# A change to a kernel

A Trainium2 kernel in Tile. Each change is traced through the code before it is run; then its result is given, and at the end why.

## The inputs

From the reference program:

~~~python
D_MODEL = 1024
BATCH = 1
SEQ = 1024
DEPTH = 1
N_META = 16
CHUNK = 64
META_PAD = (-N_META) % CHUNK
GLA_H = 4
GLA_DK = D_MODEL // 2 // GLA_H
GLA_DV = D_MODEL // GLA_H
GLA_LR = 16
GLA_TAU = 16.0
ML_H = 4
ML_DK = D_MODEL // 2 // ML_H
ML_DV = D_MODEL // ML_H
ML_CONV = 4
ML_F_BIAS = 3.0
D_FF = ((8 * D_MODEL // 3) + 127) // 128 * 128
FFN_CONV = 3
EPS = 1e-6
GLA_QK = GLA_H * GLA_DK
GLA_V = GLA_H * GLA_DV
ML_QK = ML_H * ML_DK
ML_V = ML_H * ML_DV
IN_SIZES = (GLA_QK, GLA_QK, GLA_V, GLA_V, GLA_LR,
            ML_QK, ML_QK, ML_V, ML_V, ML_H, ML_H,
            D_MODEL, D_MODEL)
N_IN = sum(IN_SIZES)
kernel_name = 'hybrid_gla_mlstm_convffn_meta'
_drawn_inputs = setup_inputs
def setup_inputs(seed: int = 0) -> dict:
    key = jax.random.key(seed)
    ks = jax.random.split(key, 24)
    nrm = lambda k, shape, s: jax.random.normal(k, shape, jnp.float32) * s
    f_off = sum(IN_SIZES[:10])
    b_in = nrm(ks[4], (DEPTH, N_IN), 0.02)
    b_in = b_in.at[:, f_off:f_off + ML_H].add(ML_F_BIAS)
    return {
        'x': jax.random.normal(ks[0], (BATCH, SEQ, D_MODEL), jnp.float32),
        'meta': nrm(ks[1], (N_META, D_MODEL), 1.0),
        'norm_mix': 1.0 + nrm(ks[2], (DEPTH, D_MODEL), 0.02),
        'w_in': nrm(ks[3], (DEPTH, D_MODEL, N_IN), D_MODEL ** -0.5),
        'b_in': b_in,
        'gla_w_gate': nrm(ks[5], (DEPTH, GLA_LR, GLA_QK), GLA_LR ** -0.5),
        'gla_b_gate': nrm(ks[6], (DEPTH, GLA_QK), 0.02),
        'gla_norm': 1.0 + nrm(ks[7], (DEPTH, GLA_DV), 0.02),
        'ml_conv_w': nrm(ks[8], (DEPTH, ML_CONV, 2 * ML_QK), ML_CONV ** -0.5),
        'ml_conv_b': nrm(ks[9], (DEPTH, 2 * ML_QK), 0.02),
        'ml_norm': 1.0 + nrm(ks[10], (DEPTH, ML_V), 0.02),
        'w_branch_gla': nrm(ks[11], (DEPTH, GLA_V, D_MODEL), GLA_V ** -0.5),
        'w_branch_ml': nrm(ks[12], (DEPTH, ML_V, D_MODEL), ML_V ** -0.5),
        'w_out': nrm(ks[13], (DEPTH, D_MODEL, D_MODEL), D_MODEL ** -0.5),
        'norm_ffn': 1.0 + nrm(ks[14], (DEPTH, D_MODEL), 0.02),
        'ffn_w_up': nrm(ks[15], (DEPTH, D_MODEL, 2 * D_FF), D_MODEL ** -0.5),
        'ffn_conv_w': nrm(ks[16], (DEPTH, FFN_CONV, 2 * D_FF), FFN_CONV ** -0.5),
        'ffn_conv_b': nrm(ks[17], (DEPTH, 2 * D_FF), 0.02),
        'ffn_w_down': nrm(ks[18], (DEPTH, D_FF, D_MODEL), D_FF ** -0.5),
        'norm_final': 1.0 + nrm(ks[19], (D_MODEL,), 0.02),
    }
def setup_inputs(seed=0):
    import zlib
    import numpy as np
    out = dict(_drawn_inputs(seed))
    spreads = {}
    factors = {'norm_mix': 3.16,
     'gla_b_gate': 8.0,
     'gla_norm': 8.0,
     'ml_conv_b': 64.0,
     'ml_norm': 64.0,
     'norm_ffn': 11.501,
     'ffn_conv_b': 11.531,
     'norm_final': 8.065}
    for name, (base, spread) in spreads.items():
        noise = np.random.default_rng([zlib.crc32(name.encode()), seed]).standard_normal(out[name].shape)
        drawn = base * np.exp(spread * noise) if base else spread * noise
        out[name] = __import__('jax').numpy.asarray(drawn.astype(out[name].dtype))
    for name, factor in factors.items():
        out[name] = (out[name] * factor).astype(out[name].dtype)
    return out
~~~

## The kernel

This version passes the check below. Parts that the changes do not touch are left out, as marked.

~~~python
from contextlib import ExitStack, nullcontext
from itertools import islice
import concourse.bass as bass
import concourse.tile as tile
from concourse import mybir
from concourse._compat import with_exitstack
from concourse.masks import make_identity
F32 = mybir.dt.float32
F32R = mybir.dt.float32r
U8 = mybir.dt.uint8
AF = mybir.ActivationFunctionType
OP = mybir.AluOpType
PSUM = bass.MemoryType.PSUM
DRAM = bass.MemoryType.DRAM
P = 128
D = 1024
NM = 16
SEQ = 1024
T = NM + SEQ
NK = D // P
NP = SEQ + 2
# ... lines 22 to 26 left out
NJ = FF // P
# ... lines 28 to 37 left out
def hybrid_kernel(ctx, tc, x, meta, norm_mix, w_in, b_in, gla_w_gate, gla_b_gate, gla_norm,
# ... lines 39 to 52 left out
    wp = wctx.enter_context(tc.tile_pool(name="wp", bufs=3))
# ... lines 54 to 107 left out
    def prep(src, shape, name):
        if name == "gk1":
            raw = hd.tile([P, T], F32, name="wr_" + name, tag="raw", bufs=1)[:, :NK * P].rearrange(
                "p (k n) -> p k n", n=P)
        else:
            raw = wp.tile(shape, F32, name="wr_" + name, tag="wr", bufs=2)
        nc.sync.dma_start(raw, src)
        wH = wp.tile(shape, F32R, name="wH_" + name, tag="wH")
        wL = wp.tile(shape, F32R, name="wL_" + name, tag="wL")
        with tc.issue_after(held[0]) if held else nullcontext():
            copied[:] = [nc.scalar.activation(wH, raw, AF.Copy).ins]
            parted[:] = [nc.vector.tensor_tensor(wL, raw, wH.bitcast(F32), OP.subtract).ins]
        return wH, wL
# ... lines 121 to 123 left out
    def prep_small():
        raw = wp.tile([P, T], F32, name="wr_lr", tag="gst", bufs=1)[:, :NK * 24].rearrange("p (k n) -> p k n", k=NK)
        at = 0
        for p0, off, n in SMALL:
            nc.sync.dma_start(raw[:, :, at:at + n], w_in[:, off:off + n].rearrange("(k p) n -> p k n", p=P))
            h = lr2[:, :, p0:p0 + n]
            nc.scalar.activation(h, raw[:, :, at:at + n], AF.Copy)
            nc.vector.tensor_tensor(lr2[:, :, 64 + p0:64 + p0 + n], raw[:, :, at:at + n], h.bitcast(F32), OP.subtract)
            at += n
    def small_proj():
        U.get(uk["lr"])
# ... lines 135 to 137 left out
        for t0, n in TH_ALL:
            pt = ps.tile([P, 512], F32, name=f"plr{t0}", tag="pj", bufs=3)
            for k in range(NK):
                first, both = (xL, 64), (xH, P)
                for j, (x, m) in enumerate((both, first) if k < NK - 1 else (first, both)):
# ... lines 143 to 153 left out
    def pack():
        lrs, K = decay_in[0], NM + 1
        nc.gpsimd.memset(wgp.bitcast(F32), 0.0)
        src = lrs[64:64 + K, :3 * P]
        for p0 in (0, 32):
            nc.scalar.activation(wgp[p0:p0 + K], src, AF.Copy)
        nc.vector.tensor_tensor(wgp[64:64 + K], src, wgp[0:K].bitcast(F32), OP.subtract)
# ... lines 161 to 165 left out
    class Units:
# ... lines 167 to 171 left out
        def get(self, u, ahead=2):
            while self.done <= min(u + ahead, len(self.specs) - 1):
                with hp(PRI_W if self.done > 2 else 1):
                    spec = self.specs[self.done]
                    self.got[self.done] = prep(*spec) if spec else prep_small()
                self.done += 1
            return self.got[u]
    PRI_W, PRI_E, PRI_Q, PRI_D, PRI_N = 2500, 2500, 600, 600, 400
    U = Units()
    def proj_cm(u, thirds, base, evac, bank=None):
        wH, wL = U.get(u, 1 if u > 2 else 0)
        for at, (t0, n) in enumerate(thirds):
            if u > 2 and at == 1:
                U.get(u, 2)
            pt = bank(t0) if bank else ps.tile([P, 512], F32, name=f"pj{u}_{t0}", tag="pj", bufs=3)
            pairs = ((wH, xH), (wH, xL), (wL, xH))
            steps = [(k, pair) for k in range(NK) for pair in pairs]
            if u < 3 and t0 == 0:
                steps = [(k, pair) for pair in pairs for k in range(NK)]
            for i, (k, (a, b)) in enumerate(steps):
# ... lines 192 to 207 left out
    def proj_v(us, bB, vt, vm):
        U.get(us[0])
        U.get(us[1], 1)
        S = []
        for j in range(2):
            pt = ps.tile([P, 512], F32, name=f"pv{us[j]}_t", tag="pj", bufs=3)
            i = 0
            for k in range(NK):
                wH, wL = (w[:, k % 4, P * j:P * (j + 1)] for w in U.got[us[k // 4]])
                for a, b in ((wH, xH), (wL, xH), (wH, xL)):
# ... lines 218 to 242 left out
        for c in range(2, NC):
# ... lines 244 to 246 left out
            for k in range(NK):
                wH, wL = U.got[us[k // 4]]
                for a, b in ((xH, wH), (xH, wL), (xL, wH)):
# ... lines 250 to 259 left out
    def u_cm(w, n0, name):
        return U.add(wsrc(w, 0, NK, n0, P), [P, NK, P], name)
    def u_v(n0, name):
        return [U.add(wsrc(w_in, 4 * g, 4, n0, DV), [P, 4, DV], f"{name}{g}") for g in range(2)]
    uk, uq, uv, ugb = {}, {}, {}, {}
    TAIL, COVER, END = (0, 1, 2), (3, 4), (7,)
    def head_units(s):
# ... lines 267 to 270 left out
        if s == 0:
            uk[1] = u_cm(w_in, O_GK + P, "gk1")
            uk["lr"] = U.add()
# ... lines 274 to 286 left out
        small.append((dst, bass.AP(tensor=ap.tensor, offset=ap.offset + off, ap=[[P, n], [1, P]])))
# ... lines 288 to 368 left out
    def turn_x(i):
        c0 = NM + P * (i - 1)
        for g in range(2):
# ... lines 372 to 375 left out
            with hp(40):
                h4 = xH[:, 4 * g:4 * g + 4, c0:c0 + P]
                rounded = nc.scalar.activation(h4, tp, AF.Copy)
                l4 = xL[:, 4 * g:4 * g + 4, c0:c0 + P]
# ... lines 380 to 392 left out
        pt = ps.tile([P, P], F32, name=f"idle{name}", tag="ot", bufs=2)
        for _ in range(n):
# ... lines 395 to 401 left out
        r1s, _ = stat_x(1)
# ... lines 403 to 417 left out
    with tc.issue_after(loads[1]), tc.issue_after(squared[0]), tc.issue_after(rest[0]):
        U.get(0, 0)
        weighed = parted[0]
    hold(rounded.ins)
    with tc.issue_after(loads[1]), tc.issue_after(rest[0]):
        U.get(1, 0)
# ... lines 424 to 427 left out
    with tc.issue_after(weighed):
# ... lines 429 to 433 left out
        with tc.issue_after(loads[3]), tc.issue_after(squared[0]), tc.issue_after(sized[0]):
            U.get(2, 0)
# ... lines 436 to 446 left out
    with tc.issue_after(last.ins):
# ... lines 448 to 457 left out
        for i, b in enumerate((16, 8, 4, 2, 1)):
            mf = mfs[:, P * (i + 1):P * (i + 2)]
            nb = P // (2 * b)
            for odd in range(2):
                half = mf[:, 64 * odd:64 * odd + 64].rearrange("p (n w) -> p n w", w=b)
                for base, sg in (((P - 1) * odd, -1), (b - 1 - (P - 1) * odd, 1)):
                    masked = nc.gpsimd.affine_select(out=half, in_=half, compare_op=OP.is_ge, fill=0.0, base=base,
# ... lines 465 to 467 left out
    def keep_masks():
        nc.vector.tensor_copy(flip, mfs[:, :P])
        for i, b in enumerate((16, 8, 4, 2, 1)):
# ... lines 471 to 483 left out
    def key_query_proj(s):
        h = s % 4
        hh = heads.setdefault(s, {})
        if s < 4:
# ... lines 488 to 491 left out
            if s == 0:
# ... lines 493 to 497 left out
                for i, _ in enumerate(small_proj()):
# ... lines 499 to 539 left out
    def merge_gate_b(j, bank=None, st=None):
        if st is None:
            st = wp.tile([P, T], F32, name=f"gb{j}", tag="gst", bufs=1)
        yield from proj_cm(ugb[j], TH_POST, T0, lambda p, t0, n: nc.scalar.activation(
            st[:, t0:t0 + n], p, AF.Copy), bank)
        nc.scalar.dma_start(gsc["b"][j], st[:, :NP])
    tsc = [dram.tile([4, P, 4, n], F32, name=f"tsc{n}") for n in (258, 256)]
    def token_sums(k, queue):
# ... lines 548 to 550 left out
        def whole(dst, i, c0):
            nc.gpsimd.tensor_tensor(dst, xH[:, i, c0:c0 + 514].bitcast(F32), xL[:, i, c0:c0 + 514].bitcast(F32), OP.add)
# ... lines 553 to 563 left out
        for i, src in enumerate((b[0], b[1], a[1], a[0])):
            for p in range(2):
                stored = queue.dma_start(tsc[p][i, :, k], src[:, 258 * p:258 * p + 258 - 2 * p])
# ... lines 567 to 569 left out
    half = [(m, c) for m in range(NP2) for c in range(2)]
    def half_load(pool, tag, w=256):
        m, c = half.pop(0)
        if w == 256:
            t = pool.tile([P, T], F32, name=f"ts{m}{c}", tag=tag, bufs=1)[:, :D] if pool else tag
        else:
            c //= w
            t = pool.tile([P, 4 * w], F32, name=f"tq{m}{c}", tag=tag, bufs=1)
        t = t.rearrange("p (i n) -> p i n", i=4)
        for k in range(2):
            nc.gpsimd.dma_start(t[:, 2 * k:2 * k + 2], w_dn[P * (2 * m + k):P * (2 * m + k + 1), :].rearrange(
                "p (i n) -> p i n", i=2)[:, :, w * c:w * c + w])
        return t, m, c, w
    def half_sums(t, m, c, w):
        for o, a, b in ((0, 1, 0), (1, 3, 1), (3, 3, 0), (2, 2, 3)):
            nc.gpsimd.tensor_tensor(t[:, o], t[:, a], t[:, b], OP.subtract)
        for i in range(2):
            nc.gpsimd.dma_start(tdn[i][m][:, :, w * c:w * c + w], t[:, 2 * i:2 * i + 2])
    raw_s = hd.tile([P, T], F32R, name="raw_s", tag="raw", bufs=1)
# ... lines 589 to 640 left out
        for _ in range(5):
# ... lines 642 to 654 left out
                nc.vector.tensor_copy(tcol[:2, 0, 2, :], tq[:2, 1, 2, 0:4])
        yield
    def post(s, oraw, om, sc):
        h = s % 4
        g = "g" if s < 4 else "m"
        after = rooted[0]
        if 4 <= s < 7:
            with tc.issue_after(after.ins):
                after = token_sums(s - 3, nc.gpsimd)
        for c in range(NC):
            o = oraw[c // 4][:, DV * (c % 4):DV * (c % 4 + 1)]
            nc.scalar.activation(o, o, AF.Copy, scale=sc[:, c + 1:c + 2])
        nc.scalar.activation(om, om, AF.Copy, scale=sc[:2, 0:1])
        nc.sync.dma_start(omd[g][h], om)
        for _ in range({3: 2, 6: 3}.get(s, 3)):
            yield
        dst = osc[g][2 * h:2 * h + 2].rearrange("t (q i) n -> i (t q) n", i=32)
        for j in range(2):
            t32 = hd.tile([P, T], F32, name=f"of{s}_{j}", tag="r", bufs=2)[:, :SEQ]
            with tc.issue_after(held[0]) if s > 2 else nullcontext():
# ... lines 675 to 681 stand in the diff
                else:
                    half_sums(*t)
            for a in range(4):
                nc.sync.dma_start(dst[:, :, 256 * a + P * j:256 * a + P * j + P],
                                  t32[32 * a:32 * a + 32].rearrange("p (b n) -> p b n", b=8))
            yield
    vms = [hd.tile([P, DV + 2], F32R, name=f"vm{i}") for i in range(2)]
    K0 = hd.tile([P, P], F32R, name="K0")
    A0 = hd.tile([P, P], F32R, name="A0", tag="wg", bufs=1)
    def stacked(dst, src):
        for p0 in (0, 32):
            nc.scalar.activation(dst[p0:p0 + NM], src, AF.Copy)
        nc.vector.tensor_tensor(dst[64:64 + NM], src, dst[:NM].bitcast(F32), OP.subtract)
    def state(name):
        return hd.tile([P, DV + 1], F32, name=name, tag="S", bufs=4)
    def first_decay():
        la = wtile("la0")
        bc = hd.tile([P, T], F32, name="bc0", tag="bc")
        heads.setdefault(0, {})["decay"] = la, bc
        for t0, n in TH_ALL:
# ... lines 702 to 709 left out
        half = NM + SEQ // 2
        with hp(PRI_E), tc.issue_after(exped.ins), tc.issue_after(lowest.ins):
            for c in (slice(0, half), slice(half, T)):
# ... lines 713 to 715 left out
    def decay(s):
# ... lines 717 to 723 left out
        if s == 3:
            for i, p0 in enumerate((32, 64)):
# ... lines 726 to 728 left out
        for pt, t0, n in pre:
# ... lines 730 to 738 left out
    def gla(s):
# ... lines 740 to 749 left out
        def split_raw(name, raw=raws[0]):
            t = wtile(name, F32R)
            h, l = t[:, :512], t[:, 512:SEQ]
            nc.scalar.activation(h, raw, AF.Copy)
            split_.append(nc.vector.tensor_tensor(l, raw, h.bitcast(F32), OP.subtract).ins)
            return h, l
        def column_sums(pt, hl):
            for i, x in enumerate(hl):
# ... lines 758 to 800 left out
        def level(b, after=None):
# ... lines 802 to 810 left out
            src = [lv(t, b)[:, :, 0, :] for t in (kv, bcv)]
            if b < 32:
                e = pk[:, :512].rearrange("p (i n h w) -> p i n h w", n=64 // b, h=2, w=b)
                pe = [e[:, :, :, 0, :], e[:, :, ::-1, 1, ::-1]]
                src = [[t.rearrange("p (i c n h w) -> p i c n h w", c=2, n=64 // b, h=2, w=b)[:, :, c, :, 0, :]
                        for c in range(2)] for t in (kv, bcv)]
            else:
                pe, src = [pe], [[t] for t in src]
            early = list(zip(pe, *src))
# ... lines 820 to 825 left out
            for eng, (e, k, _) in zip((nc.gpsimd, nc.vector), early):
                eng.tensor_tensor(e, e, k, OP.mult)
# ... lines 828 to 834 left out
        for b in (1, 2, 4, 8, 16, 32, 64):
            if len(made) > (2 if s == 0 else 1):
                c, pk = made.pop(0)
# ... lines 838 to 842 left out
        if len(made) > 2:
            c, pk = made.pop(0)
# ... lines 845 to 852 left out
        c, pk = made.pop(0)
# ... lines 854 to 858 left out
        (_, pk), = made
# ... lines 860 to 949 left out
    def mlstm(s):
# ... lines 951 to 960 left out
        MB = hd.tile([P, T], F32, name=f"MB{s}", tag="raw", bufs=1)
# ... lines 962 to 1069 left out
    def step(gens):
        if gens:
            try:
                next(gens[0])
            except StopIteration:
                gens.pop(0)
# ... lines 1076 to 1084 left out
        for _ in gen:
# ... lines 1086 to 1104 left out
    def product(out, a, b, n, start, stop):
        for k in range(4):
            for j, (x, y) in enumerate(((a[0], b[0]), (a[0], b[1]), (a[1], b[0]))):
# ... lines 1108 to 1110 left out
    def piece(pool, name, p, us_, u2, A, B):
        n = (W0, W1)[p]
        V, X, Y, Z = (pool.tile([P, 512], F32, name=f"{b}{name}_{p}", tag=f"{b}{p}") for b in "VXYZ")
# ... lines 1114 to 1132 left out
        with hp(PRI_E):
            evicted["U"] = nc.scalar.activation(u2, X[:, :n], AF.Copy).ins
# ... lines 1135 to 1138 left out
        prod(Z, "A22", "T4", False, True)
# ... lines 1140 to 1144 left out
    gs = gs_ctx.enter_context(tc.tile_pool(name="gs", bufs=1, side="right", reuse_waits="tile"))
# ... lines 1146 to 1153 left out
    def gate_weights(q):
        rg, ru = (gs.tile([P, NK, P], F32, name=f"gw{i}{q}", tag="wr3") if (2 * q + i) % 3 == 2 else
                  wp.tile([P, NK, P], F32, name=f"gw{i}{q}", tag="wr", bufs=2) for i in range(2))
        for r, g in ((rg, GATES[2 * q]), (ru, GATES[2 * q + 1])):
            nc.sync.dma_start(r, wsrc(w_in, 0, NK, g[0], P))
        def split(src, h, l):
            nc.scalar.activation(h, src, AF.Copy)
            nc.vector.tensor_tensor(l, src, h.bitcast(F32), OP.subtract)
# ... lines 1162 to 1171 left out
        split(rg, *t)
# ... lines 1173 to 1175 left out
        nc.vector.tensor_tensor(s3, rg[:, 0:4], ru[:, 0:4], OP.subtract)
        nc.vector.tensor_tensor(ru[:, 0:4], ru[:, 0:4], ru[:, 4:8], OP.add)
        a["S1"], a["S3"] = halves(place("SA"))
        split(ru[:, 0:4], *a["S1"])
        split(s3, *a["S3"])
        yield
        nc.vector.tensor_tensor(rg[:, 0:4], ru[:, 0:4], rg[:, 0:4], OP.subtract)
        nc.vector.tensor_tensor(rg[:, 4:8], rg[:, 4:8], rg[:, 0:4], OP.subtract)
        t = place("SB")
        split(rg, *t)
        a["S2"], a["S4"] = halves(t)
        yield
        t = gs.tile([P, NK, P], F32R, name=f"gA22{q}", tag="A22")
        a["A22"] = t[:, 0:4], t[:, 4:8]
        split(ru[:, 4:8], *a["A22"])
# ... lines 1191 to 1198 left out
    def token_blocks():
# ... lines 1200 to 1205 left out
        for p, c in enumerate((slice(0, W0), slice(W0, 514))):
# ... lines 1207 to 1214 left out
    def gate_block(name, p):
        c0, n = W0 * p, (W0, W1)[p]
        if name[0] == "T":
            return [t[:, :, c0:c0 + n] for t in TB[int(name[1]) - 1]]
        k0, c0 = 4 * int(name[1]) - 4, c0 + T0 + 512 * int(name[2]) - 512
        return [t[:, k0:k0 + 4, c0:c0 + n] for t in (xH, xL)]
# ... lines 1221 to 1224 left out
        _, _, _, g, j = GATES[2 * q + i]
# ... lines 1226 to 1228 left out
    def gate_finish(q):
        for i, u in enumerate(gu.pop(q)):
# ... lines 1231 to 1249 left out
    def gate_bank(name):
        return lambda t0: psG.tile([P, 512], F32, name=f"{name}_{t0}", tag=cover.pop(0))
# ... lines 1252 to 1254 left out
        for _ in range(3):
            weights_step(0)
    for i, j in enumerate(COVER):
# ... lines 1258 to 1260 left out
    for q in range(NG):
        gu[q] = [row(f"gu0{q}", "u0", 2),
                 first_row if q == 1 else row(f"gu1{q}", "o1" if q % 2 else "u1")]
        for p in range(2):
# ... lines 1265 to 1269 left out
                        weights_step(q + 1)
                if again:
                    next(g)
            last = (q, p) == (NG - 1, 1)
            if behind_ and not last:
                next(behind_)
            if p == 0:
                weights_step(q)
                if q:
                    gate_finish(q - 1)
                    weights_step(q + 1)
                else:
                    with tc.issue_after(evicted["V"]), tc.issue_after(evicted["X"]):
                        token_splits(1, (0, 2))
            next(g)
            if last:
                next(behind_)
            if p == 0 and q == 0:
                opening = dict(evicted)
                with tc.issue_after(evicted["U"]), tc.issue_after(evicted["Z"]):
                    token_splits(1, (1, 3))
                    weights_step(1)
            behind_ = g
        if q >= NK:
            for _ in range((2, 1, 1, 1, 0)[q - NK]):
                half_sums(*half_load(gs, "o0"))
    next(behind_)
    for j in END:
        ugb[j] = u_cm(w_in, O_GB + P * j, f"gb{j}")
    gate_finish(NG - 1)
    gs_ctx.close()
    mix_ctx = ctx.enter_context(ExitStack())
    r2_ctx = ctx.enter_context(ExitStack())
    r2 = r2_ctx.enter_context(tc.tile_pool(name="r2", bufs=1, side="right", reuse_waits="tile"))
    psF = ctx.enter_context(tc.tile_pool(name="psF", bufs=1, space=PSUM, reuse_waits="tile"))
    ubg = [[u_cm(w_bg, P * j, f"bg{hf}{j}") for j in range(NK)] for hf in range(2)]
    def bank(name, tag):
        return psF.tile([P, 512], F32, name=name, tag=tag)
    def part(h, l):
        x = nc.scalar.activation(h, l.bitcast(F32), AF.Copy)
        nc.vector.tensor_tensor(l, l.bitcast(F32), h.bitcast(F32), OP.subtract)
        return x
    og = {}
    def load_half(hf, groups):
        og[hf] = [], []
        k0 = 0
        for h, l in groups:
            n = h.shape[1]
            c = slice(514 * hf, 514 * hf + h.shape[2])
# ... lines 1319 to 1321 left out
            for k in range(n):
                og[hf][0].append(h[:, k])
                og[hf][1].append(l[:, k])
        return last, x
    yg = []
    def merge_tile(j):
        yg.append(r2.tile([P, T], F32, name=f"yg{j}", tag=f"Y{j}")[:, :NP])
        nc.gpsimd.dma_start(yg[j], gsc["a"][j])
    merge_tile(0)
    first_half = [r2.tile([P, NK, 514], F32R, name=f"og{p}0", tag=f"O{p}1") for p in "HL"]
    loaded, split = load_half(0, [[x[:, k:k + 2] for x in first_half] for k in range(0, NK, 2)])
    for j in END:
        wH, wL = U.get(ugb[j], 0)
        pts = [bank(f"pe{j}_{i}", tag) for i, tag in enumerate(("V1", "X1", "Y1"))]
        gb = r2.tile([P, T], F32, name=f"gb{j}", tag="hn", bufs=1)[:, :NP]
        for pt, (t0, n) in zip(pts, TH_POST):
            for k in range(NK):
                for i, (a, b) in enumerate(((wH, xH), (wH, xL), (wL, xH))):
                    nc.tensor.matmul(pt[:, :n], a[:, k, :], b[:, k, T0 + t0:T0 + t0 + n],
                                     start=(k == 0 and i == 0), stop=(k == NK - 1 and i == 2))
        with tc.issue_after(split.ins):
            for pt, (t0, n) in zip(pts, TH_POST):
                nc.scalar.activation(gb[:, t0:t0 + n], pt[:, :n], AF.Copy)
        nc.scalar.dma_start(gsc["b"][j], gb)
    r1_ctx.close()
    r1b_ctx = ctx.enter_context(ExitStack())
    r1b = r1b_ctx.enter_context(tc.tile_pool(name="r1b", bufs=1, reuse_waits="tile"))
    hold(evicted["U"])
    U.get(ubg[0][0], 1)
# ... lines 1351 to 1371 stand in the diff
        return queue.dma_start(dst.bitcast(F32), otd["m"][k0:k0 + 4, :, c0:c0 + (W0, W1)[p]].rearrange("k p c -> p k c"))
    def om_first(p, pool, tags):
        n = (W0, W1)[p]
        h, l = (pool.tile([P, 16, n], F32R, name=f"om{x}{p}a", tag=tag) for x, tag in zip("HL", tags))
        for i, name in enumerate(("B21", "B11", "T1", "T3")):
            OB[name, p] = h[:, 4 * i:4 * i + 4], l[:, 4 * i:4 * i + 4]
        for name, src in (("T1", "B12"), ("T3", "B22"), ("B11", "B11"), ("B21", "B21")):
            om_raw(OB[name, p][1], src, p)
    def om_sums(p):
        n = (W0, W1)[p]
        tags = (wp, "gst"), (r2, "hn")
        a, b = (pool.tile([P, T], F32, name=f"o{x}{p}", tag=tag, bufs=1)[:, :4 * n].rearrange("p (k n) -> p k n", n=n)
                for x, (pool, tag) in zip("ab", tags))
        b11, b21, b12, b22 = (OB[x, p][1].bitcast(F32) for x in ("B11", "B21", "T1", "T3"))
        def parts_of(name, src):
            h, l = OB[name, p]
            nc.scalar.activation(h, src, AF.Copy)
            nc.vector.tensor_tensor(l, src, h.bitcast(F32), OP.subtract)
        nc.vector.tensor_tensor(a, b22, b12, OP.subtract)
        nc.vector.tensor_tensor(b, a, b11, OP.add)
# ... lines 1392 to 1399 left out
    def om_rest(p, pool, tags):
        n = (W0, W1)[p]
        h, l = (pool.tile([P, 12 if tag == "gL6" else 16, n], F32R, name=f"om{x}{p}b", tag=tag) for x, tag in zip("HL", tags))
        for i, name in enumerate(("T2", "B22", "T4")):
# ... lines 1404 to 1412 left out
    def bm_weights(q):
        rg, ru = (wp.tile([P, NK, P], F32, name=f"bw{i}{q}", tag="wr", bufs=2) for i in range(2))
        for i, r in enumerate((rg, ru)):
            nc.sync.dma_start(r, wsrc(w_bm, 0, NK, 512 * i + P * q, P))
        def split(src, h, l):
            nc.scalar.activation(h, src, AF.Copy)
            nc.vector.tensor_tensor(l, src, h.bitcast(F32), OP.subtract)
# ... lines 1420 to 1428 left out
        split(rg, *t)
        a["A11"], a["A12"] = halves(t)
        yield
        nc.vector.tensor_tensor(s3, rg[:, 0:4], ru[:, 0:4], OP.subtract)
        nc.vector.tensor_tensor(ru[:, 0:4], ru[:, 0:4], ru[:, 4:8], OP.add)
        a["S1"], a["S3"] = halves(place("SA"))
        split(ru[:, 0:4], *a["S1"])
        split(s3, *a["S3"])
        yield
        late = nc.gpsimd if q else nc.vector
        late.tensor_tensor(rg[:, 0:4], ru[:, 0:4], rg[:, 0:4], OP.subtract)
        late.tensor_tensor(rg[:, 4:8], rg[:, 4:8], rg[:, 0:4], OP.subtract)
        t = place("SB")
        split(rg, *t)
        a["S2"], a["S4"] = halves(t)
        yield
        a["A22"] = [rest_of[1][0][:, 512 * i:512 * i + 512].rearrange("p (k n) -> p k n", n=P) for i in range(2)]
        split(ru[:, 4:8], *a["A22"])
        yield
    NQ = NK // 2
    bsteps = [bm_weights(q) for q in range(NQ)]
    def bm_step(q):
# ... lines 1451 to 1461 stand in the diff
                load_half(1, [(h[:, 0:3], l[:, 0:3]), (h[:, 3:6], l[:, 3:6]), (h[:, 6:8], l2)])
                om_first(0, r2, ("OH0", "OL0"))
        if j == 3:
            with tc.issue_after(parted[0]), tc.issue_after(copied[0]):
                om_sums(0)
        if j == 5:
            om_first(1, r1b, ("aH", "aL"))
# ... lines 1469 to 1475 stand in the diff
            for name in ("T2", "B22", "T4"):
                part(*OB[name, 0])
        if j == 2:
            with tc.issue_after(parted[0]), tc.issue_after(copied[0]):
                om_sums(1)
        if j > 5:
            bm_step(0)
    bm_step(0)
    ub = r2.tile([P, T], F32, name="bu", tag="hn", bufs=1)[:, :4 * W0].rearrange("p (a b) -> p a b", b=W0)
    sb0 = wp.tile([P, T], F32, name="sb0", tag="gst", bufs=1)[:, :4 * W0].rearrange("p (h j n) -> p h j n", h=2, j=2)
    yH, yL = ([None, None] for _ in "HL")
    om_rest(1, r1b, ("gH", "gL6"))
    for name in ("T2", "B22", "T4"):
        part(*OB[name, 1])
    sbs = [sb0, r1b.tile([P, 2, 2, 256], F32, name="sb1", tag="gL2")]
    def bm_dst(p):
        n = (W0, W1)[p]
        return ub[:, 0, :n], ub[:, 1, :n], ub[:, 2, :256], ub[:, 3, :256]
    def bm_gates(q, p):
        n, s = (W0, W1)[p], sbs[p]
        for h in range(2):
            c0 = 512 * h + W0 * p
            nc.sync.dma_start(s[:, h, :, :n], gsc["b"][q:q + 5:4, :, c0:c0 + n].rearrange("j p c -> p j c"))
        for j in range(2):
            nc.scalar.activation(s[:, :, j, :n], s[:, :, j, :n], AF.Sigmoid, bias=cc(C_GB + q + 4 * j))
    def bm_finish(q, p, which):
        n = (W0, W1)[p]
        last = q == NQ - 1
        for i in which:
# ... lines 1505 to 1508 left out
            y = yg[q + 4 * j][:, 512 * h + W0 * p + n - w:512 * h + W0 * p + n]
            nc.vector.tensor_tensor(u, u, z, OP.mult)
            (nc.vector if last else nc.gpsimd).tensor_tensor(y, u, y, OP.add)
    def y_split(j, i, whole=True):
        y = yg[j]
        if i:
            spans = [(y[:, 2:NP].rearrange("p (h q w) -> p h q w", h=2, q=2)[:, :, 1, :], slice(0, 2), slice(0, 256))]
        elif whole:
# ... lines 1517 to 1558 left out
    uo = [[[U.add(wsrc(w_o, 4 * g, 4, DV * n, DV), [P, 4, DV], f"wo{i}{n}{g}") for g in range(2)]
# ... lines 1560 to 1562 left out
    rb = mix_ctx.enter_context(tc.tile_pool(name="rb", bufs=1, reuse_waits="tile"))
    hacc = [None] * (NC + 1)
    for t in (0, 1, 5, 2, 6, 3, 7, 4, 8):
        if t:
            y_split(t - 1, 1)
        a = r2.tile([P, T], F32, name=f"h{t}", tag=f"Y{t - 1}") if t else rb.tile([P, T], F32, name="h0", tag="T12")
        if t == 0:
            nc.sync.dma_start(a[:2, :D], meta[T0:NM, :])
        else:
            nc.gpsimd.dma_start(a[:, :D], x[P * (t - 1):P * t, :])
        hacc[t] = a
    gffn = wp.tile([P, T], F32, name="gffn", tag="gst", bufs=1)[:, :D]
    nc.sync.dma_start(gffn, rowb(norm_ffn, 0, D))
    hsc = dram.tile([NC, P, D], F32, name="hsc")
    hss = const.tile([P, NC + 1, 4], F32, name="hss")
    nc.vector.memset(hss, 0.0)
    def second_piece():
        for p in "HL":
            Bt[p, 1] = r2.tile([P, 16, W1], F32R, name=f"B{p}1t", tag=f"O{p}0")
            t = r2.tile([P, 16, W1], F32R, name=f"B{p}1r", tag=f"O{p}1")
# ... lines 1583 to 1589 stand in the diff
    Br, Bt = {}, {}
    for p in "HL":
        t = rb.tile([P, 28, W0], F32R, name=f"B{p}0", tag=f"B{p}0")
        Br[p, 0], Bt[p, 0] = t[:, :12, :], t[:, 12:, :]
    halo = const.tile([P, NK, 2], F32, name="halo")
    hT = {}
    parts = []
    def norm2a(t):
        n = 2 if t == 0 else P
        if t:
            nc.sync.dma_start(hsc[t - 1], hacc[t][:, :D])
        ss = const.tile([P, 1], F32, name=f"hs{t}", tag="hs", bufs=2)
        nc.vector.tensor_reduce(ss, hss[:, t, :], mybir.AxisListType.X, OP.add)
        v = const.tile([P, 1], F32, name=f"hv{t}", tag="hv", bufs=2)
        nc.vector.tensor_scalar(v, ss, 1.0 / D, EPS, OP.mult, OP.add)
        rs = const.tile([P, 1], F32, name=f"hr{t}", tag="hr", bufs=2)
        nc.gpsimd.tensor_tensor(rs, v, mhalf, OP.pow)
        hn = r2.tile([P, T], F32, name=f"hn{t}", tag="hn", bufs=1)[:, :D]
        nc.vector.scalar_tensor_tensor(hn[:n], hacc[t][:n, :D], rs[:n], gffn[:n], OP.mult, OP.mult)
        return hn
# ... lines 1610 to 1624 left out
    def combos(i):
        p, c0 = i // 2, 128 * (i % 2) + (2 if i == 1 else 0)
        o, w = (0, 130) if i == 0 else (2, 128)
        A, B = hT[1 + i][:, :, o:130], hT[5 + i][:, :, o:130]
        t12, t34 = (rb.tile([P, 8, 130], F32, name=f"T{g}_{i}", tag=f"T{g}")[:, :, :w] for g in (12, 34))
        def block(dst, r0, n, src):
            h = dst["H", p][:, r0:r0 + n, c0:c0 + w]
            nc.scalar.activation(h, src, AF.Copy)
            x = nc.vector.tensor_tensor(dst["L", p][:, r0:r0 + n, c0:c0 + w], src, h.bitcast(F32), OP.subtract)
            parts.append(x)
        if p:
            block(Br, 0, 8, A)
        nc.vector.tensor_tensor(t12[:, 0:4], B[:, 0:4], A[:, 0:4], OP.subtract)
        nc.vector.tensor_tensor(t12[:, 4:8], B[:, 4:8], t12[:, 0:4], OP.subtract)
        nc.vector.tensor_tensor(t34[:, 0:4], B[:, 4:8], B[:, 0:4], OP.subtract)
        nc.vector.tensor_tensor(t34[:, 4:8], A[:, 4:8], t12[:, 4:8], OP.subtract)
        jobs = ((Br, 0, 8, A), (Br, 8, 4, B[:, 4:8]), (Bt, 0, 8, t12), (Bt, 8, 8, t34))
        if i == 2:
            jobs = jobs[1:]
        if i == 3:
            jobs = ((Bt, 0, 4, t12[:, 0:4]), (Bt, 8, 4, t34[:, 0:4]), (Bt, 4, 4, t12[:, 4:8]),
                    (Br, 8, 4, B[:, 4:8]), (Bt, 12, 4, t34[:, 4:8]))
        for job in jobs:
            block(*job)
    nth = 0
    PAIRS = {}
    def prep_pair(q):
        late = nc.gpsimd if q > 1 else nc.vector
        rg = wp.tile([P, NK, P], F32, name=f"rg{q}", tag="wr", bufs=2)
        nc.sync.dma_start(rg, wsrc(w_up, 0, NK, P * q, P))
        ru = wp.tile([P, NK, P], F32, name=f"ru{q}", tag="wr", bufs=2)
        nc.sync.dma_start(ru, wsrc(w_up, 0, NK, FF + P * q, P))
        sa = r2.tile([P, NK, P], F32, name=f"SA{q}", tag="Y0")
        sb = r2.tile([P, NK, P], F32, name=f"SB{q}", tag="Y4")
        def split(src, h, l, eng=nc.vector):
            nc.scalar.activation(h, src, AF.Copy)
            eng.tensor_tensor(l, src, h.bitcast(F32), OP.subtract)
        def two(src, name):
            nonlocal nth
            nth += 1
            if nth % 4 == 0:
                h, l = spare["H"], spare["L"]
            else:
                h, l = (wp.tile([P, NK, P], F32R, name=f"{p}{name}_{q}", tag="w" + p) for p in "HL")
            split(src, h, l)
            return [(h[:, 4 * i:4 * i + 4], l[:, 4 * i:4 * i + 4]) for i in range(2)]
        a = PAIRS[q] = {}
        a["A11"], a["A12"] = two(rg, "A1")
        yield
        nc.vector.tensor_tensor(sa[:, 0:4], ru[:, 0:4], ru[:, 4:8], OP.add)
        nc.vector.tensor_tensor(sa[:, 4:8], rg[:, 0:4], ru[:, 0:4], OP.subtract)
        a["S1"], a["S3"] = two(sa, "SA")
        yield
        late.tensor_tensor(sb[:, 0:4], sa[:, 0:4], rg[:, 0:4], OP.subtract)
        late.tensor_tensor(sb[:, 4:8], rg[:, 4:8], sb[:, 0:4], OP.subtract)
        a["S2"], a["S4"] = two(sb, "SB")
        yield
        raw = spare["raw"]
        nc.sync.dma_start(raw, wsrc(w_up, 4, 4, FF + P * q, P))
        t = r2.tile([P, NK, P], F32R, name=f"A22_{q}", tag="Y1")
        a["A22"] = t[:, 0:4], t[:, 4:8]
        split(raw, *a["A22"], late)
        yield
    us = {}
    BLOCK = {"B11": (Br, 0), "B21": (Br, 4), "B22": (Br, 8), "T1": (Bt, 0), "T2": (Bt, 4), "T3": (Bt, 8), "T4": (Bt, 12)}
    def up_block(name, p):
        src, r0 = BLOCK[name]
        return [src[x, p][:, r0:r0 + 4] for x in "HL"]
    adr = [dram.tile([NP2, 2, P, n, 256], F32, name=f"adr{i}") for i, n in enumerate((4, 3))]
    even = []
    def up_piece(q, p):
        if p == 0:
            us[q] = [r2.tile([P, T], F32, name=f"ug{q}", tag="Y5"), r2.tile([P, T], F32, name=f"uu{q}", tag="Y2")] \
                if q % 2 == 0 else [rb.tile([P, T], F32, name=f"u{i}{q}", tag=f"T{g}") for i, g in enumerate((12, 34))]
        return piece(psF, f"u{q}", p, us[q], spare["u2"], PAIRS[q], up_block)
    def gate_pair(q):
        cv = []
        for i, (u, tag) in enumerate(zip(us[q], ("Y6", "Y3"))):
            jj = q + NJ * i
            y = r2.tile([P, T], F32, name=f"cv{q}_{i}", tag=tag)[:, :SEQ]
            nc.scalar.activation(y, u[:, 2:NP], AF.Identity, bias=fc[:, 3, jj:jj + 1], scale=fc[:, 2, jj:jj + 1])
            for j in (1, 0):
                nc.vector.scalar_tensor_tensor(y, u[:, j:SEQ + j], fc[:, j, jj:jj + 1], y, OP.mult, OP.add)
            cv.append(y)
        g, u_ = cv
# ... lines 1710 to 1713 left out
        eng = nc.sync if q < NJ - 1 else nc.gpsimd
        def store(ph, i, src):
            eng.dma_start(adr[ph][m][:, :, i, :].rearrange("r p c -> p r c"), src.rearrange("p (r c) -> p r c", r=2))
# ... lines 1717 to 1720 left out
        e = even.pop()
# ... lines 1722 to 1727 left out
        for ph, i, src in ((0, 1, a[:, :512]), (1, 2, a[:, 512:]), (0, 2, s1), (0, 3, s3), (1, 0, s2), (1, 1, s4)):
            store(ph, i, src)
    hn = []
    def spare_row():
        t = wp.tile([P, T], F32, name="u2raw", tag="gst", bufs=1)
        spare["u2"] = t[:, :2 * W0].rearrange("p (a b) -> p a b", b=W0)
        spare["raw"] = t[:, 2 * W0:2 * W0 + 512].rearrange("p (k n) -> p k n", n=P)
    def second_norm():
        u, a = hn.pop(0)
# ... lines 1737 to 1741 left out
    def out_product(pt, t, us_, ks, n):
        pc, hf, t0 = (t - 1) % 4 // 2, (t - 1) // 4, 128 * ((t - 1) % 2)
        at = slice(t0 + 2 - 2 * pc, t0 + 2 - 2 * pc + P)
        for k in ks:
            wH, wL = U.got[us_[k // 4]]
            yh, yl = yH[pc][:, k, hf, at], yL[pc][:, k, hf, at]
            for i, (a, b) in enumerate(((yh, wH), (yh, wL), (yl, wH))):
                nc.tensor.matmul(pt[:, :DV], a, b[:, k % 4, :],
                                 start=(k == 0 and i == 0), stop=(k == NK - 1 and i == 2))
    def first_product(pt, j, us_, ks):
        for k in ks:
            wH, wL = (w[:, k % 4, P * j:P * (j + 1)] for w in U.got[us_[k // 4]])
            yh, yl = yH[0][:, k, 0], yL[0][:, k, 0]
            for i, (a, b) in enumerate(((wH, yh), (wL, yh), (wH, yl))):
# ... lines 1756 to 1761 left out
        pt, p0 = po_bank(n, 1, "Y0"), po_bank(n, 0, "Z0")
# ... lines 1763 to 1779 left out
    first_rows = rb.tile([P, T], F32, name="first_rows", tag="T34")[:, :516]
    for n in range(4):
        us_ = uo[0][n]
        for u in us_:
            U.get(u)
        c0, c1, p5, p6 = (po_bank(n, t, tag) for t, tag in (("c0", "X1"), ("c1", "V0"), (5, "X0"), (6, "V1")))
        low, high = range(NK // 2), range(NK // 2, NK)
        for ks in ((0, 4, 1, 5), (2, 6, 3), (7,)) if n == 0 else [range(NK)]:
            for j, pt in enumerate((c0, c1)):
# ... lines 1789 to 1814 left out
    for n in range(4):
        for u in uo[1][n]:
            U.get(u)
        for it, t in enumerate([3, 7, 4, 8]):
# ... lines 1819 to 1821 left out
            elif it == 2:
                pts = [po_bank(n, x, tag) for x, tag in ((4, "Y0"), (8, "Z0"))]
                for ks in (low, high):
                    out_product(pts[0], 4, uo[1][n], ks, n)
                    if ks == low:
                        out_product(pts[1], 8, uo[1][n], ks, n)
                pt = pts[0]
            else:
                pt = pts[1]
# ... lines 1831 to 1842 left out
        for _ in range(3):
# ... lines 1844 to 1846 left out
    half[:] = [(m, 128 * i + 256 * c) for m, c in half for i in range(2)]
    quarter = []
    behind = None
    for q in range(NJ):
        for p in range(2):
            g = up_piece(q, p)
            if q == 0 and p == 0:
                next(g)
                second_norm()
                next(g)
                next(g)
                second_norm()
                next(g)
                with tc.issue_after(parts[-1].ins):
                    prep_step(1)
                continue
            next(g)
            if p == 1:
                prep_step(q + 1)
            next(g)
            if p == 1:
                prep_step(q + 1)
            last = (q, p) == (NJ - 1, 1)
            if behind and not last:
                next(behind)
            if p == 1 and quarter:
                half_sums(*quarter.pop())
            if p == 0:
                prep_step(q)
                gate_pair(q - 1)
                prep_step(q + 1)
                if half:
                    quarter.append(half_load(rb, "quarter", P))
            next(g)
            if last:
                next(behind)
            behind = g
    next(behind)
    PHASES = ((("V", 1, (0, 1)), ("X", 0, (0, 0)), ("Y", 2, (1, 0)), ("Z", 3, (1, 1))),
              (("X", 0, (0, 1)), ("Y", 1, (1, 0)), ("Z", 2, (0, 0))))
    seq = [(r, ph, m) for r in range(2) for ph in range(2) for m in range(NP2)]
    KEPT = (NP2 - 2, NP2 - 1)
    at = seq.index((1, 0, 0))
    seq[at:at + NP2] = [(1, 0, m) for m in KEPT + tuple(m for m in range(NP2) if m not in KEPT)]
    class Places:
        def __init__(self, rows_):
            self.wH, self.wL, (self.aH, self.aL) = rows_[0:2], rows_[2:4], rows_[4:6]
    queued = []
    def transfer(dst, s):
        with tc.issue_after(queued[0].ins) if queued else nullcontext():
            queued[:] = [nc.sync.dma_start(dst, s)]
    def fill(i, pl, weights=True, amid=None):
        r, ph, m = seq[i]
        jobs = []
        if weights:
            j, raw = (0, 1)[ph], raw_tile(i)
            n = (1024, 512)[ph]
            if ph:
                transfer(raw[:, :n], w_dn[P * (2 * m + 1):P * (2 * m + 2), 512:1024])
            else:
                transfer(raw.rearrange("p (k n) -> p k n", k=2), wsrc(w_dn, 2 * m, 2, 0, 512))
            jobs.append((pl.wH[j], pl.wL[j], raw, n, None))
            j = 1 - j
            jobs.append((pl.wH[j], pl.wL[j], pl.wL[j].bitcast(F32), 1024, tdn[ph][m].rearrange("p j c -> p (j c)")))
        jobs.append((pl.aH, pl.aL, pl.aL.bitcast(F32), (1024, 768)[ph], adr[ph][m][r].rearrange("p j c -> p (j c)")))
        for at, (h, l, raw, n, s) in enumerate(jobs):
            if amid and at == len(jobs) - 1:
                amid()
            h, l, raw = h[:, :n], l[:, :n], raw[:, :n]
            if s is not None:
                transfer(raw, s)
            nc.scalar.activation(h, raw, AF.Copy)
            filled[i] = nc.vector.tensor_tensor(l, raw, h.bitcast(F32), OP.subtract).ins
# ... lines 1920 to 1924 left out
    def down(i, j, which="VXYZ", c=slice(0, 512)):
# ... lines 1926 to 1928 left out
        for b, ai, (wt, wn) in PHASES[ph]:
# ... lines 1930 to 1932 left out
            wH, wL = (x[wt][:, 512 * wn:512 * wn + 512] for x in (pl.wH, pl.wL))
            for k, (p, q) in enumerate(((aH, wH), (aH, wL), (aL, wH))):
# ... lines 1935 to 1937 left out
    for i, (r, ph, m) in enumerate(seq):
# ... lines 1939 to 1943 left out
    def wtiles(i, tags):
        return [wp.tile([P, D], F32R, name=f"dw{i}{n}", tag=tag, bufs=2 if tag == "wr" else None)
                for n, tag in enumerate(tags)]
    def row6(t):
        return Places([t[:, k, :] for k in range(6)])
    def raw_tile(i):
        if i < 6 or i % 2 == 0:
            return wp.tile([P, D], F32, name=f"rd{i}", tag="wr", bufs=2)
        return rb.tile([P, T], F32, name=f"rd{i}", tag="T12" if i % 4 == 1 else "T34")[:, :D]
    def home_first(i):
        y = [r2.tile([P, T], F32R, name=f"dy{k}", tag=k, bufs=1 if k == "hn" else None)[:, :D]
             for k in ("Y0", "Y4", "hn", "Y5")]
        h, l = wtiles(i, ("wH", "wL"))
        return Places([y[0], y[1], l, y[2], h, y[3]])
    def home_weights(i):
        return Places(wtiles(i, ("wH", "wL") * 3))
    def home_blocks(p):
        return lambda i: row6(rb.tile([P, 6, D], F32R, name=f"db{i}", tag=f"B{p}0"))
    ring = [home_first, home_blocks("H"), home_blocks("L")]
    with hp(PRI_D):
        for i in range(FIRST):
            used[i] = ring[i](i)
            with tc.issue_after(evicted["U"]) if i == 0 else nullcontext():
# ... lines 1967 to 1989 left out
    def add(acc, h, bank):
        nc.vector.tensor_tensor(acc[:, h], bank, acc[:, h], OP.add)
# ... lines 1992 to 1997 left out
    def finish(r, j):
        acc = acc_of(r, j)
        end = (r, j) == (1, 1)
        if end:
            f0 = rb.tile([P, T], F32, name="f0", tag="T12")[:, :D]
# ... lines 2003 to 2005 left out
        def root(i, cols=None):
            v = const.tile([P, 1], F32, name=f"fv{r}{j}{i}", tag="hv", bufs=2)
            nc.vector.tensor_scalar(v, ss[i][:, i:i + 1], 1.0 / D, EPS, OP.mult, OP.add)
            for c in cols or [1 - i]:
# ... lines 2010 to 2023 left out
        with hp(400 if j == 0 else 200):
# ... lines 2025 to 2036 left out
            elif r:
                scaled(0)
            if end:
                for c, q in zip((0, 2), QUARTERS):
# ... lines 2041 to 2065 left out
    def ahead(i):
        nonlocal fetched
        while fetched < min(i + 1 + AHEAD, len(seq)):
            r, ph, m = seq[fetched]
            with hp(PRI_F):
                pl = ring[0](fetched)
                again = (r, ph) == (1, 0) and m in KEPT
                if again:
                    pl.wH, pl.wL = kept[m]
# ... lines 2075 to 2078 left out
                if (r, ph) == (0, 0) and m in KEPT:
                    kept[m] = pl.wH, pl.wL
                    back.append(ring.pop(0))
                else:
                    ring.append(ring.pop(0))
# ... lines 2084 to 2121 left out
def kernel(**inputs):
# ... lines 2123 to 2129 left out
    for name in _INS:
        a = _np.ascontiguousarray(inputs[name])
        arrays[f"in_{name}_dram"] = a
        args.append(nc.dram_tensor(f"in_{name}_dram", a.shape, _mybir.dt.from_np(a.dtype), kind="ExternalInput").ap())
    for i, (shape, dtype) in enumerate(_OUTS):
        dt = _mybir.dt.from_np(_np.dtype(dtype))
        args.append(nc.dram_tensor(f"out_{i}_dram", shape, dt, kind="ExternalOutput").ap())
# ... lines 2137 to 2140 left out
~~~

## The check

Each version is built for the chip and then run in the instruction-level simulator with its race detector on. The run must end, and the outputs must be finite and agree with the reference within bounds. A version can fail by a data race, a semaphore race, a deadlock, NaN or inf, wrong values, a read of memory that it has not written, or a refusal by the build. The simulator fills memory that was never written with NaN and refuses most reads of bytes that still belong to an earlier tile. Tile gives a tile its slot at its first write; tiles of one tag take their slots in the order in which the code first writes them, while other ready work may be reordered; a deadlock over slots is found when the kernel is built.

## Change 1, to the kernel above

~~~diff
--- before.py
+++ after.py
@@ -675,7 +675,7 @@
                 nc.vector.transpose(t32.rearrange("p (b c j) -> p c b j", b=8, c=4),
                                     oraw[j][:, :SEQ].rearrange("p (c b j) -> p c b j", c=4, b=8))
             yield
-            if 4 <= s < 6:
+            if 4 <= s < 7:
                 if j == 0:
                     with tc.issue_after(after.ins):
                         t = half_load(wp, "gst")
@@ -1351,21 +1351,23 @@
     hold(split.ins)
     U.get(ubg[0][0], 2)
     hold()
-    def bg_tile(hf, j, kouter):
-        wH, wL = U.get(ubg[hf][j])
+    def bg_tiles(hf, js, kouter):
+        ws = [U.get(ubg[hf][j]) for j in js]
         tags = ("V0", "X0"), ("Y0", "Z0"), ("V1", "X1"), ("Y1", "Z1")
-        pts = [bank(f"bg{hf}{j}_{i}", tag) for i, tag in enumerate(tags[j % 4])]
+        pts = [[bank(f"bg{hf}{j}_{i}", tag) for i, tag in enumerate(tags[j % 4])] for j in js]
         cols = ((0, W0), (W0, 256)) if hf == 0 else ((0, 256), (256, 256))
-        for k, i in [(k, i) for k in range(NK) for i in range(2)] if kouter else \
-                    [(k, i) for i in range(2) for k in range(NK)]:
+        steps = [(k, t, i) for t in range(len(js)) for i in range(2) for k in range(NK)]
+        for k, t, i in sorted(steps, key=lambda s: s[0]) if kouter else steps:
             c0, n = cols[i]
+            wH, wL = ws[t]
             for x, (a, b) in enumerate(((wH, og[hf][0]), (wH, og[hf][1]), (wL, og[hf][0]))):
-                nc.tensor.matmul(pts[i][:, :n], a[:, k, :], b[k][:, c0:c0 + n],
+                nc.tensor.matmul(pts[t][i][:, :n], a[:, k, :], b[k][:, c0:c0 + n],
                                  start=(k == 0 and x == 0), stop=(k == NK - 1 and x == 2))
         with hp(PRI_E):
-            for pt, (c0, n) in zip(pts, cols):
-                z = yg[j][:, 514 * hf + c0:514 * hf + c0 + n]
-                nc.vector.tensor_tensor(z, pt[:, :n], z, OP.mult)
+            for t, j in enumerate(js):
+                for pt, (c0, n) in zip(pts[t], cols):
+                    z = yg[j][:, 514 * hf + c0:514 * hf + c0 + n]
+                    nc.vector.tensor_tensor(z, pt[:, :n], z, OP.mult)
     OB, rest_of, omt = {}, {}, [dram.tile([2, P, 4, n], F32, name=f"omt{n}") for n in (W0, W1)]
     def om_raw(dst, name, p, queue=nc.sync):
         k0, c0 = 4 * int(name[1]) - 4, 512 * int(name[2]) - 512 + W0 * p
@@ -1451,11 +1453,14 @@
         if q < NQ:
             next(bsteps[q])
     for j in range(NK):
-        for i in ((1, 2, 3, 4), (), (), (5,), (6,), (7,), (), ())[j]:
-            merge_tile(i)
+        if j < NK - 1:
+            merge_tile(j + 1)
         opened = nc.scalar.activation(yg[j], yg[j], AF.Sigmoid, bias=cc(C_GA + j))
-        bg_tile(0, j, j < 1)
         if j == 1:
+            bg_tiles(0, (0, 1), True)
+        elif j:
+            bg_tiles(0, (j,), False)
+        if j == 2:
             with tc.issue_after(opened.ins), tc.issue_after(loaded.ins):
                 h = r1b.tile([P, NK, 512], F32R, name="ogH1", tag="gH")
                 l, l2 = (r1b.tile([P, n, 512], F32R, name=f"ogL1{n}", tag=f"gL{n}") for n in (6, 2))
@@ -1469,7 +1474,7 @@
     s3 = r1b.tile([P, 4, P], F32, name="bS3", tag="S3")
     u2 = r1b.tile([P, W0], F32, name="bu2", tag="u2")[:, None, :].to_broadcast([P, 2, W0])
     for j in range(NK):
-        bg_tile(1, j, False)
+        bg_tiles(1, (j,), False)
         if j == 0:
             om_rest(0, r2, ("OH1", "OL1"))
         if j == 1:
@@ -1583,7 +1588,7 @@
             Br[p, 1] = t[:, :12, :]
             spare[p] = t[:, 12:, :].rearrange("p a (b n) -> p (a b) n", n=P)
     spare_block = rb.tile([P, 28 * W0], F32, name="spare_block", tag="BH0")
-    hz = [half_load(None, spare_block[:, 1024 * i:1024 * i + 1024]) for i in range(5)]
+    hz = [half_load(None, spare_block[:, 1024 * i:1024 * i + 1024]) for i in range(3)]
     for z in hz:
         half_sums(*z)
     spare = {}
~~~

### Trace

1. The hunks, in order.
 - Hunk 1: `post` runs `half_load(wp, "gst")` and `half_sums` for s = 4, 5, 6 instead of s = 4, 5. It touches the `gst` slot, the list `half` and the DRAM tiles `tdn`.
 - Hunk 2: `bg_tile` becomes `bg_tiles`, over a tuple of j. It touches weight tags `wH`/`wL`, eight PSUM tags and `yg`.
 - Hunk 3: `merge_tile` is spread over j, tiles 0 and 1 run together, and the second-half load moves from j == 1 to j == 2.
 - Hunk 4: the second half calls `bg_tiles(1, (j,), False)`.
 - Hunk 5: `hz` makes 3 half loads into `spare_block` instead of 5.

2. Hunk 1, the slot. `gst` has `bufs=1`. For s = 6, j = 0 writes `t`; j = 1 runs `half_sums(*t)`, which subtracts in place and stores to `tdn`. Is `after` an instruction at s = 6? `if 4 <= s < 7:` already sets it from `token_sums(s - 3, nc.gpsimd)`, which is used as `after.ins` for s = 4 and 5 on the same path. Could another `gst` tile be first written between the two steps, for example `st` in `merge_gate_b`? It would wait for the release of `t`, which needs the subtractions and two stores. Those read only `t`, so that wait alone closes no cycle. The interleaving of generators is in left-out lines; nothing printed shows a cycle.

3. Hunk 1, operands. `half_load` with w = 256 gives `[P, 4, 256]` from a `[P, T]` tile cut to 1024 columns. `half_sums` uses GpSimd on SBUF only and GpSimd DMA to DRAM, so no PSUM operand appears. Legal.

4. Hunk 2, banks. For js = (0, 1) the tags are V0, X0 and Y0, Z0: four distinct banks. Each accumulation keeps its own bank, so a `first_mm` clearing its whole 2 KiB bank, as the Trainium skill's PSUM page states, cannot touch another open group. Width is at most W0 = 258 fp32 (from `W1` = 256 and the 514-column halves), inside 512.

5. Hunk 2, step order. `steps` holds (k, t, i); `sorted(..., key=lambda s: s[0])` is stable, so at k = 0 the order is t0 i0, t0 i1, t1 i0, t1 i1, then k = 1, up to k = 7. `start` is true at k = 0, x = 0 once per bank, and `stop` at k = 7, x = 2. For a single tile without kouter the order is i outer, k inner, as in the old code. Evacuation indexes `pts[t]` and `yg[j]` with the matching j. Closed.

6. Hunk 2, weight slots. `wp` has bufs = 3. `U.get(u0)` keeps units through u0+2; `U.get(u0+1)` also prepares u0+3. Does the fourth `wH` tile wait on unit 0, whose matmuls are traced later? Yes: its first write waits for the release of unit 0, after all accessors of unit 0. Do those matmuls need unit 3? They need units 0 and 1, `og` and two bank pairs, none of which comes from unit 3. Unit 3 is waiting work and the PE proceeds. The output stage has the same shape: `for u in us_: U.get(u)` takes two consecutive units with ahead = 2 before either is consumed. The three slots hold units 0, 1, 2 while the pair runs, so no cycle follows.

7. Hunk 3, `yg`. Tile 0 is loaded before the loop. Trip j = 0 loads tile 1 and applies Sigmoid to tile 0. Trip j = 1 loads tile 2, applies Sigmoid to tile 1 and runs the pair, so both gates are ready. Trip j = 6 loads tile 7; j = 7 loads none. All eight are loaded before their Sigmoid. Closed.

8. Hunk 3, the moved block. `load_half(1, ...)` and `om_first(0, ...)` now come at j = 2. Their readers are `om_sums(0)` at j = 3 and the second-half loop. Both remain later. `opened` is the Sigmoid of tile 2, which needs only tile 2's DMA. Closed. Hunk 4 calls the same arithmetic with one tile, reading `og[1]` filled at j = 2.

9. Hunk 5 and hunk 1 together: who writes all of `tdn`? `half = [(m, c) for m in range(NP2) for c in range(2)]`. D_FF = ((8·1024//3)+127)//128·128 = 2816, so NJ = 22. The blocks `2 * m + k` pair the 22 row blocks, giving NP2 = 11 and 22 entries.

10. Consumption before the quarters.
 - `post`: formerly 2 (s = 4, 5), now 3.
 - Gate stage: `(2, 1, 1, 1, 0)[q - NK]`. The gates are 8 + 8 + 8, plus the gate-b columns not in TAIL (3), COVER (2) or END (1), so 2: 26 in all and NG = 13. q reaches 12, agreeing with the tuple's five entries. Five halves.
 - `hz`: formerly 5, now 3.
 Old total 12, leaving 10 halves. New total 11, leaving 11 halves.

11. The quarter stage. `half[:] = [(m, 128 * i + 256 * c) for m, c in half for i in range(2)]` doubles them: 20 formerly, 22 now. Loads occur at `if p == 0:` ... `if half: quarter.append(half_load(rb, "quarter", P))`. For q = 0, p = 0 the branch ends in `continue`, so that trip loads nothing. q = 1 loads the first; q = 10 the tenth; q = 21 the twenty-first. There are 21 places. The old 20 fit; the new 22 do not.

12. Is the last load also stored? `half_sums(*quarter.pop())` runs at p = 1 of the same q, so q = 21 stores the twenty-first. Which entry stays in `half`? Entries are popped from the front, so the last one: (10, 384), which is `c //= w` = 3, columns 384 to 511 of `tdn[0][10]` and `tdn[1][10]`, for both j planes. After the loop come `next(behind)` and the down stage; no printed line pops `half` again.

13. Is that region read? `fill` transfers `tdn[ph][m].rearrange("p j c -> p (j c)")`, all 1024 columns, for each m. With m = 10 the read covers columns 384 to 511 of both planes, which no `half_sums` wrote. m = 10 is in `KEPT`, but its weights are still filled once per phase with `weights`. By the code, the copied rows are then matmul operands of the down projection.

14. Could an unprinted line take the missing half? Some lines are left out, and another `half_load` there cannot be excluded by reading. The printed counts are consistent with the old version: 20 quarters for 21 places. The finding rests on those.

15. Weighing. The slot, bank and gate checks close. The count in steps 10 to 13 fails on every schedule: the change gives up two halves from `hz`, takes one in `post`, and pushes two more quarters into a loop with room for one. The forecast is a read of DRAM bytes in `tdn[0][10]` that were never written, with NaN as its consequence.

Verdict before the run: it reads memory that it has not written, or goes out of bounds (chance of passing: 11 in 100).

### Result

The version produced NaN or inf.

~~~text
NonfiniteError: tdn0_428 has 32768 nan elements, 25%
~~~

## Trying a fix

Steps 10 to 13 found it: `tdn0_428` is likely `tdn[0][10]`, and 32768 = 128·2·128 elements, 25%, are the stranded quarter. A repair can take one more half before the quarters; `hz` is best, since `post` took over one of its five, not two.

~~~diff
--- before.py
+++ after.py
@@ -1589,5 +1589,5 @@
             spare[p] = t[:, 12:, :].rearrange("p a (b n) -> p (a b) n", n=P)
     spare_block = rb.tile([P, 28 * W0], F32, name="spare_block", tag="BH0")
-    hz = [half_load(None, spare_block[:, 1024 * i:1024 * i + 1024]) for i in range(3)]
+    hz = [half_load(None, spare_block[:, 1024 * i:1024 * i + 1024]) for i in range(4)]
     for z in hz:
         half_sums(*z)
~~~

The early halves become 3 + 5 + 4 = 12, so 10 remain and give 20 quarters for 21 places, as in the version that passed. Four views end at column 4096 of `spare_block`, which has 28·258 = 7224 columns and held five before. The remaining risk is a second fault hidden by the first, in the paired first-half products or in the left-out lines; the traced checks make it small. Chance of passing: 88 in 100.

The patched version passed the check.

The run confirms that one more half before the quarters ends the NaN; the patched version was not run on a chip. The patch cures the fault: all 22 halves are taken. It puts back one of the two halves that the change removed from `hz`. An entry of `(2, 1, 1, 1, 0)` could be raised instead, untried. The other hunks passed only together, so none is proven alone.

## Why change 1 failed

The code gives the rule: each (m, column half) of `tdn` must be produced by `half_sums` before `fill` transfers `tdn[ph][m].rearrange("p j c -> p (j c)")`. Before the change the early stages took enough halves for the quarter loop to empty `half`; nothing else in the printed code empties it. By the code a chip would be harmed too (not run): whatever those DRAM bytes hold would become down-projection weights.

The trace in hindsight. The forecast was right in its cause; the run reported it as NaN, the consequence that step 15 names, and not as a refused read. Steps 10 to 12 decided it and hold when recounted. Step 10's "26 in all and NG = 13" rests on inference, since `GATES` is left out, but the five-entry tuple supports it. Step 13's "once per phase" is loose: the printed `again` in `ahead` reuses kept weights only for r = 1, ph = 0, so ph = 1 would likely be filled for both r, and the call of `fill` is left out; either way the unwritten columns are read. The failing run, and the pass of the patched version, settle step 14's doubt: no hidden line took the last quarter. Step 2's interleaving and step 6's weight slots also rested partly on left-out lines; the patched version keeps both hunks and passed, so the build found no cycle there.

To carry over. When a change moves items of a shared work list between stages, add up what every stage takes and compare the remainder with the places in the last stage, counting doubled entries and skipped trips.
